# A change to a kernel

A Trainium2 kernel in raw Bass for eight cores. Each change is traced through the code before it is run; then its result is given, and at the end why.

## The inputs

From the reference program:

~~~python
D_MODEL = 1024
BATCH = 8
SEQ = 2048
DEPTH = 4
DEC_BATCH = 128
DEC_SEQ = 1
N_MIXERS = 2
EXPAND = 2
D_INNER = EXPAND * D_MODEL
A_EXPAND_RATIO = 128
A_HEADS = D_MODEL // A_EXPAND_RATIO
A_DK = A_EXPAND_RATIO
A_DV = D_INNER // A_HEADS
A_CHUNK = 64
B_CHUNK = 128
B_GROUPS = 8
B_DG = D_INNER // B_GROUPS
PLE_DIM = 256
N_A = (DEPTH + 1) // 2
N_B = DEPTH // 2
EPS = 1e-6
def setup_inputs(seed: int = 0) -> dict:
    key = jax.random.key(seed)
    ks = jax.random.split(key, 24)
    nrm = jax.random.normal
    f32 = jnp.float32
    return {
        "x_prompt": nrm(ks[0], (BATCH, SEQ, D_MODEL), f32),
        "x_sample": nrm(ks[1], (DEC_BATCH, DEC_SEQ, D_MODEL), f32),
        "state_hgrn": nrm(ks[2], (N_A, DEC_BATCH, A_HEADS, A_DK, A_DV), f32),
        "p_prompt": nrm(ks[3], (DEPTH, BATCH, SEQ, PLE_DIM), f32),
        "p_sample": nrm(ks[4], (DEPTH, DEC_BATCH, DEC_SEQ, PLE_DIM), f32),
        "norm_mix": 1.0 + 0.05 * nrm(ks[5], (DEPTH, D_MODEL), f32),
        "w_in_a": nrm(ks[6], (N_A, D_MODEL, 3 * D_INNER), f32) * D_MODEL ** -0.5,
        "lb_logits": nrm(ks[7], (N_A, A_HEADS * A_DK), f32),
        "gnorm_a": 1.0 + 0.05 * nrm(ks[8], (N_A, A_DV), f32),
        "w_out_a": nrm(ks[9], (N_A, D_INNER, D_MODEL), f32) * D_INNER ** -0.5,
        "w_in_b": nrm(ks[10], (N_B, D_MODEL, 3 * D_INNER), f32) * D_MODEL ** -0.5,
        "ln_v_g": 1.0 + 0.05 * nrm(ks[11], (N_B, D_INNER), f32),
        "ln_v_b": 0.02 * nrm(ks[12], (N_B, D_INNER), f32),
        "w_spatial": nrm(ks[13], (N_B, B_GROUPS, B_CHUNK, B_CHUNK), f32) * B_CHUNK ** -0.5,
        "b_spatial": 1.0 + 0.1 * nrm(ks[14], (N_B, B_GROUPS, B_CHUNK), f32),
        "w_out_b": nrm(ks[15], (N_B, D_INNER, D_MODEL), f32) * D_INNER ** -0.5,
        "norm_ple": 1.0 + 0.05 * nrm(ks[16], (DEPTH, D_MODEL), f32),
        "w_ple_gate": nrm(ks[17], (DEPTH, D_MODEL, D_MODEL), f32) * D_MODEL ** -0.5,
        "w_ple_proj": nrm(ks[18], (DEPTH, PLE_DIM, D_MODEL), f32) * PLE_DIM ** -0.5,
        "norm_final": 1.0 + 0.05 * nrm(ks[19], (D_MODEL,), f32),
    }
~~~

## The kernel

This version passes the check below. Parts that the changes do not touch are left out, as marked.

~~~python
from contextlib import ExitStack
import numpy as np
import concourse.bass as bass
import concourse.mybir as mybir
from concourse.bass_utils import run_bass_kernel_spmd
F32 = mybir.dt.float32
BF16 = mybir.dt.bfloat16
AF = mybir.ActivationFunctionType
ALU = mybir.AluOpType
NCORES = 8
NTOK = 2048
NS = 16
NT = NTOK + NS
EPS = 1e-6
PW = 1040
# ... lines 16 to 22 left out
def together(main, side):
    for k, st in enumerate(main):
        yield st
        yield from side.get(k, ())
def squares(u, kts):
    return [("nsq", u + (kt,)) for kt in kts]
# ... lines 29 to 52 left out
def both_norms(done, coming):
    side = end_of_norm(done)
# ... lines 55 to 57 left out
def ple_phase(i, p):
# ... lines 59 to 62 left out
    if p == 1:
        yield "out2", (i, p, 1)
# ... lines 65 to 76 left out
    yield from together([("ple", (i, p, 0, m)) for m in range(8)], side)
    if p == 1:
        yield "ple2", (i, p)
    yield from together([("ple", (i, p, 1, m)) for m in range(8)], both_norms(n0, n1))
# ... lines 81 to 87 left out
def mixer_a(i, p):
    def q_parts(n, b):
        c = (i, p, n)
        return [("qq", c + (b,)), ("qf", c + (b,)), ("qs", c + (b,)), ("qr", c + (b,)), ("qk", c + (b,))]
# ... lines 92 to 97 left out
    if p == 1:
# ... lines 99 to 101 left out
        yield "sprep", c0
    yield from qb[2:]
    outs = [("out", (i, p, 0, b, m)) for m in range(8) for b in range(2)]
    if p == 1:
        outs.append(("out2", (i, p, 0)))
    for h in range(8):
# ... lines 108 to 117 left out
        else:
            qa = [[st] for st in q_parts(h + 1, 0)]
            qb = [[st] for st in q_parts(h + 1, 1)]
# ... lines 121 to 134 left out
        if p == 1 and h > 0:
            seq += [("sfin", (i, p, h - 1)), ("tls", (i, p, h - 1))]
# ... lines 137 to 146 left out
        seq += [("rb", c + (1,)), ("tl", c + (0,))] + qa[4] + su[3] + qb[1] + [("ra", c + (3,))] + qb[2]
        if h >= 4 and not last:
            seq += out(1)
        seq += su[4] + so[1] + nv[0] + [("rb", c + (2,))] + qb[3] + su[5] + [("tp", c + (0,))] + nv[1] + su[6] + so[2] + [("rb", c + (3,)), ("tl", c + (1,))]
        seq += nv[2] + su[7] + qb[4]
        if p == 1 and not last:
            seq += [("q2", n), ("vz", n + (8,)), ("sprep", n)]
# ... lines 154 to 156 left out
    if p == 1:
        yield "sfin", (i, p, 7)
        yield "tls", (i, p, 7)
# ... lines 160 to 163 left out
def mixer_b(i, p):
# ... lines 165 to 184 left out
    if p == 1:
        outs.append(("out2", (i, p, 0)))
# ... lines 187 to 192 left out
    yield from together(uz(0) + uz(1), {0: [("bstat", (i, p))], 1: [("bln", (i, p, lt)) for lt in range(4)], 3: [("bln", (i, p, lt)) for lt in range(4, ntile(p))]})
    yield "w", (("wuz", i, p, 2), 0)
    for k in range(2, 16):
        for st in together(uz(k), {0: sp(k - 2)[0:1], 1: sp(k - 2)[1:]}):
            yield st
# ... lines 198 to 217 left out
ORDER = list(order())
def of(stage):
    return [a for st, a in ORDER if st == stage]
def build():
# ... lines 222 to 247 left out
    with es:
# ... lines 249 to 256 left out
        hT = sb("hT", [128, 8, PW])
# ... lines 258 to 263 left out
        C45 = sb("C45", [128, 2, 512])
        TG = [C45[:, 0, :], C45[:, 1, :]]
# ... lines 266 to 270 left out
        ring = [ps("pR%d" % t, [128, 512]) for t in range(4)]
# ... lines 272 to 337 left out
        def products():
            for st, a in ORDER:
                if st in ("qq", "qf", "q2", "vz", "out", "out2", "sprep", "su", "so", "bv", "uz2"):
                    yield (st,) + a
                elif st in ("ple", "ple2"):
                    yield ("g" + st,) + a
                    yield ("p" + st,) + a
                elif st == "uz":
                    yield ("u",) + a
                    yield ("z",) + a
                elif st == "bset" and a[2] == 1:
                    yield ("bc",) + a[:2] + (0,)
                    yield ("bc",) + a[:2] + (1,)
                elif st == "tps":
                    yield ("ts",) + a
                elif st == "nln":
# ... lines 354 to 358 left out
        s_e = [sem("bank%d_read" % t) for t in range(4)]
        def slot(key):
            return (R[key] - 1) % 4
        def read(key):
            return s_e[slot(key)], (R[key] - 1) // 4 + 1
        NRM = number(of("nln"))
        s_sq, s_add, s_rs, s_hn = sems("square", "squares_added", "rstd", "hn")
        PLE = number((st,) + a for st, a in ORDER if st in ("ple", "ple2"))
        s_h = sem("ple_added")
# ... lines 368 to 373 left out
        for key, t in of("w"):
# ... lines 375 to 378 left out
        def w_last(key):
# ... lines 380 to 384 left out
            if kind == "wo":
                return max(R["out", i, p, key[3], 1, key[4] * 4 + 3], R.get(("out2", i, p, key[3]), 0))
# ... lines 387 to 395 left out
        QB = number(of("qk"))
# ... lines 397 to 400 left out
        TR = number([(("k",) + a if st == "ktr" else ("og",) + a) for st, a in ORDER if st in ("ktr", "tp")])
# ... lines 402 to 406 left out
        OSS = number(x for st, a in ORDER for x in ([a[:3] + (2 * a[3],), a[:3] + (2 * a[3] + 1,)] if st == "rb" else [a + (8,)] if st == "sfin" else []))
        OG = number(x for st, a in ORDER for x in ([a] if st == "rb" else [a + (8,)] if st == "sfin" else []))
        TL = number(of("tl"))
        SU = number(of("su"))
        SO = number(of("so"))
        FS = number((st,) + a for st, a in ORDER if st in ("qf", "q2"))
# ... lines 413 to 434 left out
        BST = number(of("bstat"))
        LN = number(of("bln"))
        UZ = number((st,) + a for st, a in ORDER if st in ("uz", "uz2"))
        SP = number((st,) + a for st, a in ORDER if st in ("sp", "sps"))
# ... lines 439 to 449 left out
            def wait_ge(self, s, n):
                if n > self.past.get(s.num, 0):
                    self.h.wait_ge(s, n)
                    self.past[s.num] = n
# ... lines 454 to 456 left out
        def run(stages):
            for st, a in ORDER:
                if st in stages:
                    stages[st](*a)
        def cols(p, b):
            return 512 * b, 512
        def program_pe():
# ... lines 464 to 467 left out
            def bank(key):
                s, n = read(key)
                pe.wait_ge(s, n - 1)
                return ring[slot(key)]
# ... lines 472 to 479 left out
            def proj_q(st, off, i, p, h, b):
# ... lines 481 to 483 left out
                pp = bank((st, i, p, h, b))
# ... lines 485 to 573 left out
            def sprep(i, p, h):
                c = (i, p, h)
                pe.wait_ge(s_smp, 2 * SMP[c])
                pp = bank(("sprep",) + c)
# ... lines 578 to 607 left out
            def out2(i, p, g):
                if i % 2 == 0:
                    pe.wait_ge(*read(("ts", i, p, 4 * g + 3)))
                else:
                    pe.wait_ge(s_gs, SP["sps", i, p, 8 * g + 7])
                pp = bank(("out2", i, p, g))
# ... lines 614 to 620 left out
            def ple(i, p, b, m):
                key = ("wg", i, p, m // 4)
                w = wview(key, 512)
                wp = wview(("wp", i, p), 1024)
                w_ready(key)
                pp = bank(("gple", i, p, b, m))
                c0 = 512 * b
                for kt in range(8):
                    hn_ready("e", i, p, b, kt)
                    ins = mm(pp[:, :], lhsT=w[:, kt, (m % 4) * 128:(m % 4 + 1) * 128], rhs=hn[:, kt, c0:c0 + 512], start=(kt == 0), stop=(kt == 7))
                ins.then_inc(s_r, 1)
                w_ready(("wp", i, p))
                pe.wait_ge(d_p, 16 * (4 * p + i + 1))
                pp = bank(("pple", i, p, b, m))
                mm(pp[:, :], lhsT=wp[:, 0, m * 128:(m + 1) * 128], rhs=pTs[:, 0, c0:c0 + 512], start=True, stop=False)
                mm(pp[:, :], lhsT=wp[:, 1, m * 128:(m + 1) * 128], rhs=pTs[:, 1, c0:c0 + 512], start=False, stop=True).then_inc(s_r, 1)
            def ple2(i, p):
                wp = wview(("wp", i, p), 1024)
                hn_ready("e", i, p, 1)
                pp = bank(("gple2", i, p))
                for m in range(8):
                    w = wview(("wg", i, p, m // 4), 512)
                    for kt in range(8):
                        ins = mm(pp[:, 16 * m:16 * m + 16], lhsT=w[:, kt, (m % 4) * 128:(m % 4 + 1) * 128], rhs=hn[:, kt, 1024:1040], start=(kt == 0), stop=(kt == 7))
                ins.then_inc(s_r, 1)
                pp = bank(("pple2", i, p))
                for m in range(8):
                    for a in range(2):
                        ins = mm(pp[:, 16 * m:16 * m + 16], lhsT=wp[:, a, m * 128:(m + 1) * 128], rhs=pTs[:, a, 1024:1040], start=(a == 0), stop=(a == 1))
                ins.then_inc(s_r, 1)
# ... lines 651 to 697 left out
            run(dict(nln=nln, qq=qq, qf=qf, q2=q2, vz=vz, ktr=ktr, att=att, ra=ra, rb=rb, tp=tp, tps=tps, sprep=sprep, su=su, so=so, out=out, out2=out2,
                     ple=ple, ple2=ple2, bset=bset, bv=bv, uz=uz, uz2=uz2, sp=sp, sps=sps))
        def program_act():
            act = Q(nc.scalar)
            fn = nc.scalar.activation
            def done(key):
                act.wait_ge(*read(key))
            def nsq(kind, i, p, b, kt):
                n = NRM[kind, i, p, b]
                w = width(p, b)
                if kind == "e":
                    done(("out", i, p, 1, b, kt))
                    if w > 512:
                        done(("out2", i, p, 1))
                elif i == 0:
                    act.wait_ge(d_x[b][kt // 2], 16 * (p + 1))
                else:
                    act.wait_ge(s_h, PLE["ple", i - 1, p, b, kt])
                    if w > 512:
                        act.wait_ge(s_h, PLE["ple2", i - 1, p])
# ... lines 718 to 724 left out
                fn(out=t[:, 0:w], in_=hT[:, kt, 512 * b:512 * b + w], func=AF.Square).then_inc(s_sq, 1)
            def nln(kind, i, p, b):
# ... lines 727 to 732 left out
                fn(out=RS[:, 0:512], in_=ring[slot(key)][:, 0:512], func=AF.Ln, bias=EPS, scale=1.0).then_inc(s_e[slot(key)], 1)
                if w > 512:
                    k2 = ("n2",) + u
                    act.wait_ge(s_r, R[k2])
                    fn(out=RS[:, 512:528], in_=ring[slot(k2)][:, 0:16], func=AF.Ln, bias=EPS, scale=1.0).then_inc(s_e[slot(k2)], 1)
                    done(k2)
                done(key)
                fn(out=RS[:, 0:w], in_=RS[:, 0:w], func=AF.Exp, scale=-0.5).then_inc(s_rs, 1)
            def qq(i, p, h, b):
# ... lines 742 to 746 left out
                fn(out=xset(b)[0][:, :], in_=ring[slot(key)][:, :], func=AF.Silu).then_inc(s_e[slot(key)], 1)
            def qf(i, p, h, b):
# ... lines 749 to 758 left out
                fn(out=X[1][:, :], in_=ring[slot(key)][:, :], func=AF.Tanh, scale=0.5).then_inc(s_e[slot(key)], 1)
                done(key)
                j = i // 2
                fn(out=X[2][:, :], in_=X[1][:, :], func=AF.Identity, bias=lbv[:, 2, j, h:h + 1], scale=lbv[:, 1, j, h:h + 1]).then_inc(s_f, 1)
            def q2(i, p, h):
                c = (i, p, h)
                key = ("q2",) + c
                pp = ring[slot(key)]
                act.wait_ge(s_r, R[key])
                old = sample_before(c, 2)
                if old is not None:
                    act.wait_ge(*read(("su",) + old + (7,)))
                    act.wait_ge(s_qp, SMP[old])
                fn(out=qS[:, h % 2, :], in_=pp[:, 0:16], func=AF.Silu)
                if SMP[c] > 1:
                    act.wait_ge(s_f, FS[("q2",) + sample_before(c)])
                fn(out=tS[:, :], in_=pp[:, 16:32], func=AF.Tanh, scale=0.5).then_inc(s_e[slot(key)], 1)
                done(key)
                j = i // 2
                fn(out=fS[:, h % 2, :], in_=tS[:, :], func=AF.Identity, bias=lbv[:, 2, j, h:h + 1], scale=lbv[:, 1, j, h:h + 1]).then_inc(s_f, 1)
            def vz(i, p, h, lt):
# ... lines 780 to 782 left out
                if lt < 8:
                    if before(c) is not None:
                        act.wait_ge(s_og, OG[before(c) + (lt // 2,)])
                    fn(out=szh[:, lt, :], in_=ring[slot(key)][:, 256:512], func=AF.Silu).then_inc(s_e[slot(key)], 1)
                else:
                    if SMP[c] > 2:
                        act.wait_ge(s_og, OG[sample_before(c, 2) + (8,)])
                    fn(out=szs[:, h % 2, :], in_=ring[slot(key)][0:16, 256:512], func=AF.Silu).then_inc(s_e[slot(key)], 1)
# ... lines 791 to 796 left out
            def state_copy(c, t):
# ... lines 798 to 807 left out
                fn(out=Sb[:, t % NSB, :], in_=Sf[:, h % 2, :], func=AF.Copy, scale=mch[:, h % 2, t:t + 1]).then_inc(s_sb, 1)
            def state_end(c, t):
                i, p, h = c
                if t == 0 and p == 0:
                    act.wait_ge(d_sp[h % 2], 16 * (state_turn(c) - 1))
                if c + (t,) in SBN:
                    act.wait_ge(s_sb, SBN[c + (t,)])
                act.wait_ge(s_u, U[c + (t,)])
                fn(out=Sf[:, h % 2, :], in_=Sx[:, t % 2, :], func=AF.Copy, scale=lch[:, h % 2, t:t + 1]).then_inc(s_st, 1)
            def ra(i, p, h, j):
                c = (i, p, h)
                if j == 0 and p == 1:
                    state_copy(c, 0)
                for t in (2 * j, 2 * j + 1):
                    state_end(c, t)
                    if t < 7:
                        state_copy(c, t + 1)
            def rb(i, p, h, j):
                c = (i, p, h)
                act.wait_ge(s_o, RB[c + (j,)])
                if before(c) is not None:
                    act.wait_ge(s_tr, TR[("og",) + before(c) + (j // 2,)])
                    act.wait_ge(s_re, TL[before(c) + (j // 2,)] - 2)
                for e in range(2):
                    lt = 2 * j + e
                    fn(out=og[:, lt, :], in_=pO[:, 256 * e:256 * e + 256], func=AF.Square, scale=1.0 / 16.0, accum_out=ssq[:, h % 2, lt:lt + 1]).then_inc(s_ss, 1)
            def sfin(i, p, h):
                c = (i, p, h)
                done(("so",) + c + (3,))
                if SMP[c] > 1:
                    act.wait_ge(s_r, R[("ts",) + sample_before(c)])
                fn(out=ogs[:, :], in_=osb[:, :], func=AF.Square, scale=1.0 / 16.0, accum_out=ssq[0:16, h % 2, 8:9]).then_inc(s_ss, 1)
            def su(i, p, h, g):
                a = (i, p, h, g)
                n = SU[a]
                act.wait_ge(d_in[pair_tile(a)], 16 * pair_turn(a))
                if n > 4:
                    old = sus[n - 5]
                    act.wait_ge(s_r, R[("so",) + old[:3] + (old[3] // 2,)])
                s0 = (2 * g) % 8
                nc.scalar.copy(out=snb[:, s0:s0 + 2, :], in_=ssm[pair_tile(a)][:, :, :]).then_inc(s_sn, 1)
            def tp(i, p, h, q):
                c = (i, p, h)
                j = i // 2
                act.wait_ge(s_tr, TR[("og",) + c + (q,)])
                if i == 0 and p == 1:
                    act.wait_ge(d_y, 32)
                for e in range(2):
                    ins = fn(out=gT[:, 2 * h + e, q * 512:(q + 1) * 512], in_=pTr[:, e * 512:(e + 1) * 512], func=AF.Copy, scale=csb[:, C_GN + j * 2 + e:C_GN + j * 2 + e + 1])
                ins.then_inc(s_trd, 1)
            def tps(i, p, h):
                c = (i, p, h)
                j = i // 2
                key = ("ts",) + c
                act.wait_ge(s_r, R[key])
                pp = ring[slot(key)][:, 0:16].bitcast(BF16)
                for e in range(2):
                    ins = fn(out=gT[:, 2 * h + e, 1024:1040], in_=pp[:, 16 * e:16 * e + 16], func=AF.Copy, scale=csb[:, C_GN + j * 2 + e:C_GN + j * 2 + e + 1])
                ins.then_inc(s_e[slot(key)], 1)
            def gate(st, a, n):
                key = ("g" + st,) + a
# ... lines 869 to 875 stand in the diff
                gate("ple2", a, 128)
            def bv(i, p, vc, lt):
                key = ("bv", i, p, vc, lt)
                k = BV[key[1:]]
                M = 128 if lt < 8 else 16
                t = TG[k % 2]
                act.wait_ge(s_r, R[key])
                act.wait_ge(s_h, PLE["ple2", i - 1, p] if p == 1 else PLE["ple", i - 1, p, 1, 7])
                act.wait_ge(s_b0, BL[i, p])
                act.wait_ge(s_vr, k - 2)
                act.wait_ge(s_g2, k - 1)
                fn(out=t[0:M, :], in_=ring[slot(key)][0:M, :], func=AF.Gelu_apprx_tanh, accum_out=st1[0:M, lt, vc:vc + 1]).then_inc(s_e[slot(key)], 1)
                done(key)
                fn(out=junkB[0:M, :], in_=t[0:M, :], func=AF.Square, accum_out=st2[0:M, lt, vc:vc + 1]).then_inc(s_g2, 1)
            def uz(i, p, k, b):
                n = UZ["uz", i, p, k, b]
                ku, kz = ("u", i, p, k, b), ("z", i, p, k, b)
                tu, tz = (C[0], C[1]) if n % 2 == 0 else (C[2], C[3])
                act.wait_ge(s_r, R[ku])
                act.wait_ge(s_gz, n - 2)
                fn(out=tu[:, :], in_=ring[slot(ku)][:, :], func=AF.Gelu_apprx_tanh).then_inc(s_e[slot(ku)], 1)
                act.wait_ge(s_r, R[kz])
                fn(out=tz[:, :], in_=ring[slot(kz)][:, :], func=AF.Tanh, scale=0.5).then_inc(s_tz, 1)
            def uz2(i, p, k):
                n = UZ["uz2", i, p, k]
                key = ("uz2", i, p, k)
                tu, tz = (C[0], C[1]) if n % 2 == 0 else (C[2], C[3])
                act.wait_ge(s_r, R[key])
                act.wait_ge(s_gz, n - 2)
                fn(out=tu[:, 0:16], in_=ring[slot(key)][:, 0:16], func=AF.Gelu_apprx_tanh)
                fn(out=tz[:, 0:16], in_=ring[slot(key)][:, 16:32], func=AF.Tanh, scale=0.5).then_inc(s_tz, 1)
            nrm = of("nln")
            sus = of("su")
            act.wait_ge(s_setup, 1)
            fn(out=lbv[:, 0, 1, :], in_=lbv[:, 0, 1, :], func=AF.Sigmoid).then_inc(s_lb, 1)
            run(dict(nsq=nsq, nln=nln, qq=qq, qf=qf, q2=q2, vz=vz, ktr=ktr, ra=ra, rb=rb, sfin=sfin, su=su, tp=tp, tps=tps, ple=ple, ple2=ple2, bv=bv, uz=uz, uz2=uz2))
        def program_dve():
            dve = Q(nc.vector)
            tt = nc.vector.tensor_tensor
            stt = nc.vector.scalar_tensor_tensor
            ts = nc.vector.tensor_scalar
            cp = nc.vector.tensor_copy
            X_AX = mybir.AxisListType.X
            def done(key):
                dve.wait_ge(*read(key))
            def nsq(kind, i, p, b, kt):
                if kt < 4:
                    return
                n = NRM[kind, i, p, b]
                w = width(p, b)
                dve.wait_ge(s_sq, 8 * (n - 1) + kt + 1)
                dve.wait_ge(s_add, 7 * (n - 1) + kt - 1)
                tt(out=SQ[0][:, 0:w], in0=SQ[0][:, 0:w], in1=SQ[1 + kt % 2][:, 0:w], op=ALU.add).then_inc(s_add, 1)
            def nhn(kind, i, p, b, q):
                n = NRM[kind, i, p, b]
                w = width(p, b)
                wbase = {"m": C_NMIX + 8 * i, "e": C_NPLE + 8 * i, "f": C_NFIN}[kind]
                dst = yst if kind == "f" else hn
                dve.wait_ge(s_rs, n)
                for kt in (2 * q, 2 * q + 1):
                    stt(out=dst[:, kt, 512 * b:512 * b + w], in0=hT[:, kt, 512 * b:512 * b + w], scalar=csb[:, wbase + kt:wbase + kt + 1],
                        in1=RS[:, 0:w], op0=ALU.mult, op1=ALU.mult).then_inc(s_hn, 1)
            def qs(i, p, h, b):
                c = (i, p, h)
                n = QS[c + (b,)]
                X = xset(b)
                dve.wait_ge(s_f, FS[("qf",) + c + (b,)])
                dve.wait_ge(s_scan, n - 1)
                if h == 0 and b == 0:
                    nc.vector.memset(ssq[:, :, :], 1.0)
# ... lines 946 to 949 left out
                nc.vector.tensor_tensor_scan(out=X[1][:, :], data0=X[2][:, :], data1=d1[:, :], initial=0.0, op0=ALU.mult, op1=ALU.max).then_inc(s_scan, 1)
            def halves(t):
                return t[:, :].rearrange("p (c a t) -> p c a t", a=2, t=64)
            def qr(i, p, h, b):
# ... lines 954 to 966 left out
                tt(out=first, in0=first, in1=mi[:, b, :].unsqueeze(2).to_broadcast([128, 4, 64]), op=ALU.mult).then_inc(s_m2, 1)
                dve.wait_ge(s_m2, n)
                nc.vector.reciprocal(out=X[3][:, :], in_=X[1][:, :]).then_inc(s_rec, 1)
            def qk(i, p, h, b):
# ... lines 971 to 977 left out
                stt(out=ktil[:, 512 * b:512 * b + 512], in0=X[2][:, :], scalar=-1.0, in1=X[3][:, :], op0=ALU.add, op1=ALU.mult).then_inc(s_kk, 1)
            def q2(i, p, h):
# ... lines 980 to 983 left out
                if old is not None:
                    dve.wait_ge(s_r, R[("sprep",) + old])
                ts(out=kkS[:, h % 2, :], in0=fS[:, h % 2, :], scalar1=-1.0, scalar2=1.0, op0=ALU.mult, op1=ALU.add).then_inc(s_smp, 1)
                dve.wait_ge(s_smp, 2 * k - 1)
                if prev is not None:
                    dve.wait_ge(s_r, R[("sprep",) + prev])
                    dve.wait_ge(s_qp, k - 1)
                tt(out=qk16[:, :], in0=qS[:, h % 2, :], in1=kkS[:, h % 2, :], op=ALU.mult).then_inc(s_smp, 1)
                tt(out=qf16[:, :], in0=qS[:, h % 2, :], in1=fS[:, h % 2, :], op=ALU.mult).then_inc(s_qf, 1)
# ... lines 993 to 995 left out
                tt(out=Qp[:, :, :], in0=qf16[:, :].unsqueeze(2).to_broadcast([128, 16, 16]), in1=id16, op=ALU.mult).then_inc(s_qp, 1)
            def vz(i, p, h, lt):
# ... lines 998 to 1001 left out
                if lt < 8:
                    if prev is not None:
                        dve.wait_ge(s_o, RB[prev + (lt // 2,)])
                    cp(out=vh[:, lt, :], in_=ring[slot(key)][:, 0:256]).then_inc(s_vc, 1)
                else:
                    if SMP[c] > 1:
                        dve.wait_ge(s_r, R[("su",) + sample_before(c) + (7,)])
                        done(("so",) + sample_before(c) + (0,))
                    cp(out=vs[:, :], in_=ring[slot(key)][0:16, 0:256]).then_inc(s_vc, 1)
            def att(i, p, h, b):
# ... lines 1012 to 1015 left out
                tt(out=attm[:, 4 * b:4 * b + 4, :], in0=pAtt[:, :].rearrange("p (t c) -> p t c", c=128), in1=maskA.unsqueeze(1).to_broadcast([128, 4, 128]), op=ALU.mult).then_inc(s_am, 1)
            def ra(i, p, h, j):
# ... lines 1018 to 1020 left out
                for e in range(2):
# ... lines 1022 to 1029 left out
                    if t == 0 and p == 0:
                        ts(out=dst, in0=pd, scalar1=-1.0, scalar2=None, op0=ALU.mult).then_inc(s_u, 1)
                    else:
                        if t == 0:
                            dve.wait_ge(d_sl[h % 2], 16 * ((SMP[c] + 1) // 2))
                        stt(out=dst, in0=Sf[:, h % 2, :], scalar=mch[:, h % 2, t:t + 1], in1=pd, op0=ALU.mult, op1=ALU.subtract).then_inc(s_u, 1)
            def rb(i, p, h, j):
                c = (i, p, h)
                dve.wait_ge(s_ss, OSS[c + (2 * j + 1,)])
                done(("vz",) + c + (2 * j + 1,))
                tt(out=og[:, 2 * j:2 * j + 2, :], in0=pO[:, :].rearrange("p (t c) -> p t c", c=256), in1=szh[:, 2 * j:2 * j + 2, :], op=ALU.mult).then_inc(s_og, 1)
            def sprep(i, p, h):
                c = (i, p, h)
                key = ("sprep",) + c
                pp = ring[slot(key)]
                dve.wait_ge(s_r, R[key])
                dve.wait_ge(s_amk, SMP[c] - 1)
                cp(out=kkST[:, :], in_=pp[0:16, 0:128])
                if SMP[c] > 1:
                    done(("so",) + sample_before(c) + (0,))
                ts(out=qks[:, 0:1], in0=pp[0:16, 128:129], scalar1=1024.0, scalar2=None, op0=ALU.mult).then_inc(s_e[slot(key)], 1)
            def su(i, p, h, g):
                a = (i, p, h, g)
                key = ("su",) + a
                t = ssm[pair_tile(a)]
                dve.wait_ge(s_r, R[key])
                dve.wait_ge(s_sn, SU[a])
                for e in range(2):
                    s = 2 * g + e
                    ins = stt(out=t[:, e, :], in0=t[:, e, :], scalar=fS[:, h % 2, s:s + 1], in1=ring[slot(key)][:, 256 * e:256 * e + 256], op0=ALU.mult, op1=ALU.add)
                ins.then_inc(s_e[slot(key)], 1)
            def so(i, p, h, k):
                c = (i, p, h)
                key = ("so",) + c + (k,)
                pp = ring[slot(key)][0:16, 0:256]
                dve.wait_ge(s_r, R[key])
                if k == 0:
                    done(("sprep",) + c)
                    if SMP[c] > 1:
                        dve.wait_ge(s_og, OG[sample_before(c) + (8,)])
                    stt(out=osb[:, :], in0=vs[:, :], scalar=qks[:, 0:1], in1=pp, op0=ALU.mult, op1=ALU.add).then_inc(s_e[slot(key)], 1)
                else:
                    done(("so",) + c + (k - 1,))
                    tt(out=osb[:, :], in0=osb[:, :], in1=pp, op=ALU.add).then_inc(s_e[slot(key)], 1)
            def sfin(i, p, h):
                c = (i, p, h)
                dve.wait_ge(s_ss, OSS[c + (8,)])
                done(("vz",) + c + (8,))
                tt(out=ogs[:, :], in0=osb[:, :], in1=szs[:, h % 2, :], op=ALU.mult).then_inc(s_og, 1)
            def out(i, p, g, b, m):
                key = ("out", i, p, g, b, m)
                dve.wait_ge(s_r, R[key])
                if g == 1:
                    done(("out", i, p, 0, b, m))
                h_ = hT[:, m, 512 * b:512 * b + 512]
                tt(out=h_, in0=h_, in1=ring[slot(key)][:, :], op=ALU.add).then_inc(s_e[slot(key)], 1)
            def out2(i, p, g):
                key = ("out2", i, p, g)
                dve.wait_ge(s_r, R[key])
# ... lines 1089 to 1109 stand in the diff
                if part == 0:
                    dve.wait_ge(d_b[0], 16 * n)
                    nc.vector.memset(st1[:, :, :], 0.0)
                    nc.vector.memset(st2[:, :, :], 0.0)
                    tt(out=wsf, in0=wsf, in1=maskB.unsqueeze(1).to_broadcast([128, 8, 128]), op=ALU.mult).then_inc(s_b0, 1)
                    dve.wait_ge(s_b0, n)
                    cp(out=WmT[:, :, :], in_=wsf)
                elif part == 1:
                    for e in range(2):
                        key = ("bc", i, p, e)
                        dve.wait_ge(s_r, R[key])
                        ts(out=vo[1][:, 512 * e:512 * e + 512], in0=ring[slot(key)][:, :], scalar1=1024.0, scalar2=None, op0=ALU.mult).then_inc(s_e[slot(key)], 1)
                else:
                    done(("bc", i, p, 0))
                    done(("bc", i, p, 1))
                    dve.wait_ge(d_b[1], 16 * n)
                    dve.wait_ge(d_b[2], 16 * n)
                    for kt in range(16):
                        stt(out=Cc[:, kt, :], in0=Rr[:, kt // 2, :], scalar=csb[:, C_LNB + j * 16 + kt:C_LNB + j * 16 + kt + 1], in1=bsb[:, kt // 2, :], op0=ALU.mult, op1=ALU.add)
                    tt(out=Dg[:, :, :], in0=w00[:, :].unsqueeze(2).to_broadcast([16, 8, 16]),
                       in1=csb[0:16, C_ID:C_ID + 16].unsqueeze(1).to_broadcast([16, 8, 16]), op=ALU.mult).then_inc(s_bc, 1)
            def bv(i, p, vc, lt):
                key = ("bv", i, p, vc, lt)
                M = 128 if lt < 8 else 16
                t = TG[BV[key[1:]] % 2]
                done(key)
                if p == 1 and lt >= 7:
                    dve.wait_ge(s_bc, BL[i, p])
                    cp(out=vo[lt - 7][0:M, vc * 512:(vc + 1) * 512], in_=t[0:M, :])
                cp(out=vraw[0:M, lt, vc * 512:(vc + 1) * 512], in_=t[0:M, :]).then_inc(s_vr, 1)
            def bstat(i, p):
                nt = ntile(p)
                n = BST[i, p]
                dve.wait_ge(s_g2, BV[i, p, 3, nt - 1])
                nc.vector.tensor_reduce(out=mr[:, 0, 0:nt], in_=st1[:, 0:nt, :], axis=X_AX, op=ALU.add)
                nc.vector.tensor_reduce(out=mr[:, 1, 0:nt], in_=st2[:, 0:nt, :], axis=X_AX, op=ALU.add).then_inc(s_mt, 1)
                dve.wait_ge(s_mt, 3 * n - 2)
                ts(out=mr[:, 0:2, 0:nt], in0=mr[:, 0:2, 0:nt], scalar1=1.0 / 2048.0, scalar2=None, op0=ALU.mult).then_inc(s_mt, 1)
                dve.wait_ge(s_mt, 3 * n - 1)
                tt(out=mr[:, 2, 0:nt], in0=mr[:, 0, 0:nt], in1=mr[:, 0, 0:nt], op=ALU.mult).then_inc(s_mt, 1)
                dve.wait_ge(s_mt, 3 * n)
                tt(out=mr[:, 2, 0:nt], in0=mr[:, 1, 0:nt], in1=mr[:, 2, 0:nt], op=ALU.subtract).then_inc(s_mv, 1)
            def bln(i, p, lt):
                M = 128 if lt < 8 else 16
                dve.wait_ge(s_mp, 2 * BST[i, p])
                dve.wait_ge(s_vr, BV[i, p, 3, lt])
                v = vraw[0:M, lt, :]
                ts(out=v, in0=v, scalar1=mr[0:M, 0, lt:lt + 1], scalar2=mr[0:M, 3, lt:lt + 1], op0=ALU.subtract, op1=ALU.mult).then_inc(s_vn, 1)
            def cv(i, p, q):
                n = CV[i, p, q]
                cs = slice(512 * q, 512 * q + 512)
                dve.wait_ge(d_ln[0], 16 * n)
                dve.wait_ge(s_vr, BV[i, p, 3, 8])
                for oi in range(2):
                    M = 128 if oi == 0 else 16
                    v = vo[oi][0:M, cs]
                    stt(out=v, in0=v, scalar=mr[0:M, 0, 7 + oi:8 + oi], in1=lnr[0][0:M, :], op0=ALU.subtract, op1=ALU.mult).then_inc(s_cva, 1)
                dve.wait_ge(s_cva, 2 * n)
                dve.wait_ge(d_ln[1], 16 * n)
                for oi in range(2):
                    M = 128 if oi == 0 else 16
                    v = vo[oi][0:M, cs]
                    stt(out=v, in0=v, scalar=mr[0:M, 3, 7 + oi:8 + oi], in1=lnr[1][0:M, :], op0=ALU.mult, op1=ALU.add).then_inc(s_cvb, 1)
            def gate_uz(n, kz, off, c0, w, k, i, p):
# ... lines 1174 to 1176 left out
                stt(out=t, in0=t, scalar=1.0, in1=ring[slot(kz)][:, off:off + w], op0=ALU.add, op1=ALU.mult).then_inc(s_e[slot(kz)], 1)
                done(kz)
                if p == 1 and k == 8:
                    dve.wait_ge(d_cv, 128 * (i // 2 + 1))
                stt(out=gT[:, k, c0:c0 + w], in0=t, scalar=0.5, in1=tu[:, 0:w], op0=ALU.mult, op1=ALU.mult).then_inc(s_gz, 1)
            def uz(i, p, k, b):
                done(("u", i, p, k, b))
# ... lines 1184 to 1186 left out
            def sp(i, p, k, q):
                n = SP["sp", i, p, k, q]
                psp, tsp = (pAtt, pO)[q], TG[q]
# ... lines 1190 to 1193 left out
                stt(out=tsp.rearrange("p (t x) -> p t x", x=128), in0=psp[:, :].rearrange("p (t x) -> p t x", x=128),
                    scalar=csb[:, C_LNG + j * 16 + k:C_LNG + j * 16 + k + 1], in1=Cc[:, k, :].unsqueeze(1).to_broadcast([128, 4, 128]),
                    op0=ALU.mult, op1=ALU.add).then_inc(s_spe, 1)
                dve.wait_ge(s_spe, n)
                dve.wait_ge(s_gz, UZ["uz", i, p, k, q])
                g = gT[:, k, q * 512:(q + 1) * 512]
                tt(out=g, in0=tsp, in1=g, op=ALU.mult).then_inc(s_gs, 1)
            def sps(i, p, k):
                n = SP["sps", i, p, k]
                j = i // 2
                t = TG[0][:, 0:16]
                dve.wait_ge(s_sp, n)
                dve.wait_ge(s_gs, n - 1)
                stt(out=t, in0=pD[:, 0:16], scalar=csb[:, C_LNG + j * 16 + k:C_LNG + j * 16 + k + 1],
                    in1=Cc[:, k, 0:1].to_broadcast([128, 16]), op0=ALU.mult, op1=ALU.add).then_inc(s_spe, 1)
                dve.wait_ge(s_spe, n)
                dve.wait_ge(s_gz, UZ["uz2", i, p, k])
                g = gT[:, k, 1024:1040]
                tt(out=g, in0=t, in1=g, op=ALU.mult).then_inc(s_gs, 1)
            dve.wait_ge(d_c, 16)
            cp(out=identb[:, :], in_=ident_f).then_inc(s_cst, 1)
            nc.vector.memset(half[:, :], -0.5)
            nc.vector.memset(lbv[:, 0, 0, :], 0.0)
            tt(out=lbv[:, 0, 1, :], in0=csb[:, C_LBL + 8:C_LBL + 16], in1=csb[:, C_LBL:C_LBL + 8], op=ALU.subtract).then_inc(s_setup, 1)
            dve.wait_ge(s_lb, 1)
            ts(out=lbv[:, 1, :, :], in0=lbv[:, 0, :, :], scalar1=-0.5, scalar2=0.5, op0=ALU.mult, op1=ALU.add).then_inc(s_setup, 1)
            ts(out=lbv[:, 2, :, :], in0=lbv[:, 0, :, :], scalar1=0.5, scalar2=0.5, op0=ALU.mult, op1=ALU.add).then_inc(s_setup, 1)
            nc.vector.memset(pAtt[:, :], 0.0).then_inc(s_setup, 1)
            run(dict(nsq=nsq, nhn=nhn, qs=qs, qr=qr, qk=qk, q2=q2, vz=vz, att=att, ra=ra, rb=rb, sprep=sprep, su=su, so=so, sfin=sfin,
                     out=out, out2=out2, ple=ple, ple2=ple2, bset=bset, bv=bv, bstat=bstat, bln=bln, cv=cv, uz=uz, uz2=uz2, sp=sp, sps=sps))
        def program_pool():
            pool = Q(nc.gpsimd)
            tt = nc.gpsimd.tensor_tensor
            ts = nc.gpsimd.tensor_scalar
            def w(key, t):
                kind, i, p = key[:3]
                j = i // 2
                if W_BEFORE[key] is not None:
                    pool.wait_ge(s_r, w_last(W_BEFORE[key]))
                if kind == "wp":
                    n = 4 * p + i
                    if n:
                        last = ((i - 1) % 4, p if i else 0)
                        pool.wait_ge(s_r, w_last(("wp",) + last))
                    c0, nc_ = p * 1024, PW if p == 1 else 1024
                    nc.gpsimd.dma_start(out=pTs[:, :, 0:nc_], in_=pTd[i, :, :, c0:c0 + nc_]).then_inc(d_p, 16)
                src = {"wq": lambda: WAQF[j, key[3]], "wv": lambda: WAVZ[j, key[3]], "wo": lambda: WO[i, key[3], key[4]], "wp": lambda: WP[i],
                       "wg": lambda: WG[i, key[3]], "wbv": lambda: WBV[j, key[3]], "wuz": lambda: WBUZ[j, key[3]]}[kind]()
                nc.gpsimd.dma_start(out=wsl[t][:, :], in_=src.rearrange("p a c -> p (a c)")).then_inc(d_w[t], 16)
            def nsq(kind, i, p, b, kt):
                if kt == 0 or kt > 3:
                    return
                n = NRM[kind, i, p, b]
                w_ = width(p, b)
                pool.wait_ge(s_sq, 8 * (n - 1) + kt + 1)
                pool.wait_ge(s_add, 7 * (n - 1) + kt - 1)
                tt(out=SQ[0][:, 0:w_], in0=SQ[0][:, 0:w_], in1=SQ[1 + kt % 2][:, 0:w_], op=ALU.add).then_inc(s_add, 1)
            def qk(i, p, h, b):
                c = (i, p, h)
                n = QB[c + (b,)]
                X = xset(b)
                pool.wait_ge(s_m2, QR[c + (b,)])
                pool.wait_ge(*read(("qq",) + c + (b,)))
# ... lines 1257 to 1262 stand in the diff
                if SMP[c] > 1:
                    pool.wait_ge(s_r, R[("su",) + sample_before(c) + (7,)])
                tt(out=Am, in0=kkST[:, :].unsqueeze(1).to_broadcast([16, 16, 128]), in1=csb[0:16, C_ID:C_ID + 16].unsqueeze(2).to_broadcast([16, 16, 128]), op=ALU.mult).then_inc(s_amk, 1)
            def tl(i, p, h, q):
                c = (i, p, h)
                n = TL[c + (q,)]
                r = rr[:, 4 * q:4 * q + 4]
                pool.wait_ge(s_ss, OSS[c + (4 * q + 3,)])
                pool.wait_ge(s_on, n - 1)
                ts(out=r, in0=ssq[:, h % 2, 4 * q:4 * q + 4], scalar1=EPS, scalar2=None, op0=ALU.add).then_inc(s_re, 1)
                pool.wait_ge(s_re, n)
                tt(out=r, in0=r, in1=half[:, 0:4], op=ALU.pow).then_inc(s_rp, 1)
                pool.wait_ge(s_rp, n)
                pool.wait_ge(s_og, OG[c + (2 * q + 1,)])
                o = og[:, 4 * q:4 * q + 4, :]
                tt(out=o, in0=o, in1=r.unsqueeze(2).to_broadcast([128, 4, 256]), op=ALU.mult).then_inc(s_on, 1)
            def tls(i, p, h):
                c = (i, p, h)
                n = SMP[c]
                r = rr[0:16, 8:9]
                pool.wait_ge(s_ss, OSS[c + (8,)])
                pool.wait_ge(s_og, OG[c + (8,)])
                pool.wait_ge(s_ons, n - 1)
                ts(out=r, in0=ssq[0:16, h % 2, 8:9], scalar1=EPS, scalar2=None, op0=ALU.add).then_inc(s_res, 1)
                pool.wait_ge(s_res, 2 * n - 1)
                tt(out=r, in0=r, in1=half[0:16, 0:1], op=ALU.pow).then_inc(s_res, 1)
                pool.wait_ge(s_res, 2 * n)
                ts(out=ogs[:, :], in0=ogs[:, :], scalar1=r, scalar2=None, op0=ALU.mult).then_inc(s_ons, 1)
            def bstat(i, p):
                n = BST[i, p]
                nt = ntile(p)
                pool.wait_ge(s_mv, n)
                ts(out=mr[:, 2, 0:nt], in0=mr[:, 2, 0:nt], scalar1=EPS, scalar2=None, op0=ALU.add).then_inc(s_mp, 1)
# ... lines 1296 to 1302 stand in the diff
                if p == 1:
                    sp.wait_ge(s_hn, 8 * NRM["f", 4, 0, k])
                w = width(p, k)
                for q in range(4):
                    nc.sync.dma_start(out=hT[:, 2 * q:2 * q + 2, 512 * k:512 * k + w], in_=xT[:, 2 * q:2 * q + 2, 1024 * p + 512 * k:1024 * p + 512 * k + w]).then_inc(d_x[k][q], 16)
            def nhn(kind, i, p, b, q):
                if kind != "f" or q != 3:
                    return
                w = width(p, b)
                sp.wait_ge(s_hn, 8 * NRM[kind, i, p, b])
                nc.sync.dma_start(out=yT[:, :, 1024 * p + 512 * b:1024 * p + 512 * b + w], in_=yst[:, :, 512 * b:512 * b + w]).then_inc(d_y, 16)
            def pair_load(n):
                i, p, h, g = sus[n - 1]
                t, turn = pair_tile(sus[n - 1]), pair_turn(sus[n - 1])
                sp.wait_ge(d_so[t], 16 * (turn - 1))
                nc.sync.dma_start(out=ssm[t][:, :, :], in_=st_in[i // 2, h, :, 2 * g:2 * g + 2, :]).then_inc(d_in[t], 16)
            def stl(i, p):
                n = SU[i, p, 0, 0]
                if i:
                    sp.wait_ge(s_hn, 8 * NRM["m", i, p, 0])
                for e in range(NSM - 1):
                    pair_load(n + e)
            def q2(i, p, h):
                c = (i, p, h)
                if i and h == 0:
                    sp.wait_ge(s_hn, 8 * NRM["m", i, p, 0])
                sp.wait_ge(d_sp[h % 2], 16 * (state_turn(c) - 1))
                nc.sync.dma_start(out=Sf[:, h % 2, :], in_=sp_out[i // 2, h, :, :]).then_inc(d_sl[h % 2], 16)
            def ra(i, p, h, j):
                if j == 3:
                    sp.wait_ge(s_st, U[i, p, h, 7])
                    nc.sync.dma_start(out=sp_out[i // 2, h, :, :], in_=Sf[:, h % 2, :]).then_inc(d_sp[h % 2], 16)
            def su(i, p, h, g):
                a = (i, p, h, g)
                n = SU[a]
                if n + NSM - 1 <= len(sus) and sus[n + NSM - 2][0] == i:
                    pair_load(n + NSM - 1)
                sp.wait_ge(*read(("su",) + a))
                t = pair_tile(a)
                nc.sync.dma_start(out=ss_out[i // 2, h, :, 2 * g:2 * g + 2, :], in_=ssm[t][:, :, :]).then_inc(d_so[t], 16)
            def bld(i, p):
                j = i // 2
                n = BL[i, p]
                sp.wait_ge(s_r, R["gple", i - 1, p, 0, 0])
                for t in range(2):
                    sp.wait_ge(d_sp[t], 16 * state_turn((i - 1, p, 6 + t)))
                if p == 1:
                    last = SU[i - 1, 1, 7, 7]
                    for t in range(NSM):
                        sp.wait_ge(d_so[t], 16 * max(pair_turn(a) for a in sus if SU[a] <= last and pair_tile(a) == t))
                nc.sync.dma_start(out=wsf, in_=wspT[j, :, :, :]).then_inc(d_b[0], 16)
                nc.sync.dma_start(out=vo[0][:, 1024:2048], in_=bspr[j, :].partition_broadcast(128)).then_inc(d_b[1], 16)
                nc.sync.dma_start(out=w00[:, :], in_=w00r[j, :].partition_broadcast(16)).then_inc(d_b[2], 16)
            def rows(n):
                i, p, q = cvs_[n - 1]
                cs = slice(512 * q, 512 * q + 512)
                nc.sync.dma_start(out=lnr[0], in_=lnraw[i // 2, 0, cs].partition_broadcast(128)).then_inc(d_ln[0], 16)
                nc.sync.dma_start(out=lnr[1], in_=lnraw[i // 2, 1, cs].partition_broadcast(128)).then_inc(d_ln[1], 16)
            def bstat(i, p):
                if p == 1:
# ... lines 1363 to 1383 left out
            run(dict(x=x, nhn=nhn, stl=stl, q2=q2, ra=ra, su=su, bld=bld, bstat=bstat, cv=cv, final=final))
# ... lines 1385 to 1390 left out
def _prep(inputs):
# ... lines 1392 to 1427 left out
    shared = dict(cst=cst, lnraw=lnraw, wspT=wspT, bspr=bspr, w00r=w00r, WAQF=WAQF, WAVZ=WAVZ, WO=WO, WBV=WBV, WBUZ=WBUZ, WG=WG, WP=WP)
    xp = f(inputs["x_prompt"]); xs = f(inputs["x_sample"])
    pp = f(inputs["p_prompt"]); psm = f(inputs["p_sample"])
    st = f(inputs["state_hgrn"])
    maps = []
    for c in range(NCORES):
# ... lines 1434 to 1437 left out
        sti = f(st[:, 16 * c:16 * c + 16].transpose(0, 2, 3, 1, 4))
        m = dict(shared)
        m.update(xT=xT, pT=pT, st_in=sti)
# ... lines 1441 to 1466 left out
~~~

## The check

Each version is built for the chip and then run in the instruction-level simulator with its race detector on. The run must end, and the outputs must be finite and agree with the reference within bounds. A version can fail by a data race, a semaphore race, a deadlock, NaN or inf, wrong values, a read of memory that it has not written, or a refusal by the build. The simulator fills memory that was never written with NaN and refuses most reads of bytes that still belong to an earlier tile. The race detector takes semaphore waits and drains, with what follows from them, as order. Queue order serves between TensorE's matmuls and transposes, except in the row-tile case below; on another engine it does not order a compute instruction's write after an earlier compute instruction's read, whatever the distance. It also counts as data races, when nothing orders them, two engines on one PSUM bank and 32-partition quadrant, reads included; two matmuls from different row tiles of one tiling mode into one bank and quadrant; and two Pool instructions in which different Q7 cores both read or both write the same 16 partitions, the cores being counted from each operand's start partition. A wait on an engine's compute instruction covers its earlier compute instructions. Most reads of SBUF or PSUM bytes last written under another tensor's name are refused, padding included.

## Change 1, to the kernel above

~~~diff
--- before.py
+++ after.py
@@ -869,7 +869,7 @@
                 k = PLE[(st,) + a]
                 act.wait_ge(s_r, R[key])
                 act.wait_ge(s_h, k - 2)
-                fn(out=TG[k % 2][:, 0:n], in_=ring[slot(key)][:, 0:n], func=AF.Tanh, scale=0.5).then_inc(s_e[slot(key)], 1)
+                fn(out=TG[k % 2][:, 0:n], in_=ring[slot(key)][:, 0:n], func=AF.Sigmoid).then_inc(s_e[slot(key)], 1)
             def ple(*a):
                 gate("ple", a, 512)
             def ple2(*a):
@@ -1089,21 +1089,16 @@
                 if g == 1:
                     done(("out2", i, p, 0))
                 tt(out=hT[:, :, 1024:1040], in0=hT[:, :, 1024:1040], in1=ring[slot(key)][:, 0:128].rearrange("p (m s) -> p m s", s=16), op=ALU.add).then_inc(s_e[slot(key)], 1)
-            def gated(st, a, n, h_):
+            def gated(st, a, n):
                 kg, kp = ("g" + st,) + a, ("p" + st,) + a
-                k = PLE[(st,) + a]
-                t = TG[k % 2][:, 0:n]
+                t = TG[PLE[(st,) + a] % 2][:, 0:n]
                 done(kg)
                 dve.wait_ge(s_r, R[kp])
-                stt(out=t, in0=t, scalar=1.0, in1=ring[slot(kp)][:, 0:n], op0=ALU.add, op1=ALU.mult).then_inc(s_e[slot(kp)], 1)
-                done(kp)
-                if st == "ple2":
-                    t = t.rearrange("p (m s) -> p m s", s=16)
-                stt(out=h_, in0=t, scalar=0.5, in1=h_, op0=ALU.mult, op1=ALU.add).then_inc(s_h, 1)
+                tt(out=t, in0=t, in1=ring[slot(kp)][:, 0:n], op=ALU.mult).then_inc(s_e[slot(kp)], 1)
             def ple(i, p, b, m):
-                gated("ple", (i, p, b, m), 512, hT[:, m, 512 * b:512 * b + 512])
+                gated("ple", (i, p, b, m), 512)
             def ple2(i, p):
-                gated("ple2", (i, p), 128, hT[:, :, 1024:1040])
+                gated("ple2", (i, p), 128)
             def bset(i, p, part):
                 j = i // 2
                 n = BL[i, p]
@@ -1257,6 +1252,20 @@
                 if before(c) is not None:
                     pool.wait_ge(s_o, RB[before(c) + (2 * b + 1,)])
                 tt(out=qtil[:, 512 * b:512 * b + 512], in0=X[0][:, :], in1=X[1][:, :], op=ALU.mult).then_inc(s_qt, 1)
+            def gated(st, a, t, h_):
+                pool.wait_ge(*read(("p" + st,) + a))
+                pool.wait_ge(s_h, PLE[(st,) + a] - 1)
+                if st == "ple2":
+                    pool.wait_ge(*read(("out2", a[0], a[1], 1)))
+                else:
+                    pool.wait_ge(*read(("out", a[0], a[1], 1) + a[2:]))
+                tt(out=h_, in0=h_, in1=t, op=ALU.add).then_inc(s_h, 1)
+            def ple(i, p, b, m):
+                a = (i, p, b, m)
+                gated("ple", a, TG[PLE[("ple",) + a] % 2], hT[:, m, 512 * b:512 * b + 512])
+            def ple2(i, p):
+                t = TG[PLE["ple2", i, p] % 2][:, 0:128].rearrange("p (m s) -> p m s", s=16)
+                gated("ple2", (i, p), t, hT[:, :, 1024:1040])
             def sprep(i, p, h):
                 c = (i, p, h)
                 pool.wait_ge(*read(("sprep",) + c))
@@ -1296,7 +1305,7 @@
                 pool.wait_ge(s_mp, 2 * n - 1)
                 tt(out=mr[:, 3, 0:nt], in0=mr[:, 2, 0:nt], in1=half[:, 0:nt], op=ALU.pow).then_inc(s_mp, 1)
             pool.wait_ge(s_setup, 4)
-            run(dict(w=w, nsq=nsq, qk=qk, sprep=sprep, tl=tl, tls=tls, bstat=bstat))
+            run(dict(w=w, nsq=nsq, ple=ple, ple2=ple2, qk=qk, sprep=sprep, tl=tl, tls=tls, bstat=bstat))
         def program_sp():
             sp = Q(nc.sync)
             def x(p, k):
~~~

### Trace

1. The diff, hunk by hunk.
 - ACT `gate`: `Tanh, scale=0.5` becomes `Sigmoid`. It reads a ring bank and writes `TG[k % 2]` (the two halves of `C45`); its waits on `s_r` and `s_h >= k - 2` are unchanged.
 - DVE `gated`: two `stt` become one in-place `tt` on `TG`, which increments `s_e`. `done(kp)` and the `hT` update with its `s_h` increment are gone.
 - DVE `ple`, `ple2`: one argument fewer.
 - Pool gains `gated`, `ple`, `ple2`: waits on `s_e` and `s_h`, then `hT += TG`, incrementing `s_h`.
 - Pool `run`: `ple` and `ple2` are added to the stage table.

2. Values. The old path gave t = tanh(g/2), then (t+1)*p, then 0.5*that + h. Since 0.5*(tanh(g/2)+1) = sigmoid(g), the new path h + sigmoid(g)*p is the same number. `Sigmoid` is already used on `lbv`. The Trainium skill gives sigmoid a small ulp budget (ScalarE: Activation LUTs), far below anything that would matter here. No factor 0.5 is lost.

3. Operands. The DVE `tt` takes one SBUF tensor and one PSUM bank, and writes SBUF. The Pool `tt` takes `hT` and `TG` only, both SBUF, so the skill's PSUM rule that GpSimd cannot access PSUM is kept. Shapes for `ple`: `hT[:, m, 512*b:...]` is [128,512] and so is `TG`. For `ple2`: `TG[...][:, 0:128]` viewed with s=16 is [128,8,16], as is `hT[:, :, 1024:1040]`. All start at partition 0, so each Q7 core keeps its own 16 partitions.

4. `TG` rotation. First trip, k=1: ACT writes `TG[1]` with no `s_h` wait. DVE waits `done(kg)` and `s_r`, multiplies in place and increments `s_e`. Pool waits `read(("pple",...))`, adds, and `s_h` becomes 1. k=2 uses `TG[0]`. At k=3 ACT rewrites `TG[1]` only after `s_h >= 1`, which is Pool's read at k=1. That Pool read itself followed the DVE write. On the last trip of a half, m=7, the same distance of two holds. At 17 stages per layer when p=1, the parity simply continues through `PLE`.

5. `s_h` as a semaphore. Its printed increments are now only Pool's. Pool waits `s_h >= PLE - 1` before each add, so the values rise one by one in stage order. The wait also orders each Pool add after the preceding one.
 ACT's `nsq` waits `PLE["ple", i-1, p, b, kt]`, which still names the add for tile kt, and `PLE["ple2", ...]` for the wide half.

6. Does Pool write `hT` before its older accessors finish? DVE `out` (g=1) wrote the tile; Pool waits for `read(("out", a[0], a[1], 1) + a[2:])`, that is ("out", i, p, 1, b, m), and for `("out2", i, p, 1)` in `ple2`. Both keys are in `products()`.
 DVE `nhn` of the "e" norm read the tile. PE needs its `hn` before gple, so it precedes the DVE `tt`; a wait on that `tt` covers earlier DVE instructions. ACT's squares of the "e" norm precede the gate on ACT, and the chain ACT, DVE, Pool covers them. Those orders are complete.

7. Do later accessors of `hT` still follow the write, now that DVE is not the writer? DVE `nhn` of layer i+1 waits `s_rs`, which ACT increments after all eight squares, whose `nsq` waited `s_h` up to ple(b,7), and `ple2` where w > 512. DVE `out` of layer i+1 waits `s_r` of a product whose `gT` comes from that same `hn`, so it follows too.
 The "f" norm goes through `nsq` with i=4 and the same wait. SP's reload of `hT` for p=1 waits `s_hn` of the "f" norm, later still. Nothing in printed code depends on DVE order alone for `hT`.

8. `TG` after the phase: `bv` on ACT. At p=0 it waits `PLE["ple", i-1, 0, 1, 7]`, the last add. At p=1 it waits only `PLE["ple2", i-1, 1]`, and the printed order puts `ple2` before the eight ple(1,m). Are the Pool reads at m=6 and m=7 uncovered? Formerly `s_b0`, a DVE increment, could also cover the DVE reads; it does not cover Pool.
 ACT's own queue bears on it: the norm of half 1 has squares `nsq("m", i, 1, 1, kt)`, and kt=7 waits `s_h >= PLE["ple", i-1, 1, 1, 7]`. The phase interleaves `both_norms(n0, n1)` with ple(1,m), so those squares are placed in the ple phase, ahead of `mixer_b`'s `bv`. Lines 55 to 57 and 81 to 87 are left out. For lt of 4 and more, `bv` needs half 1's `hn` in any case, so it follows that wait. On the printed shape the early `bv` is behind nsq 7 on ACT.

9. Other users of `C45`. `sp` and `sps` write `TG` on DVE in `mixer_b`, after the `bv` of that layer. The next ple gate follows through `gT`, `out` and the "e" norm. Any further alias of `C45` lies in left-out lines.

10. Can Pool's new blocking stop the machine? All engines walk the same `ORDER`. Pool's `ple` waits on DVE's same stage, which needs ACT's gate and PE's products, whose `wg` and `wp` loads come from `w` stages. ACT's gate at k waits for Pool at k-2, an earlier stage. Pool's `nsq` adds wait for squares that wait for Pool adds; the old ACT already had to find ple(kt) before nsq(kt), so the order is backward.
 A `w` placed ahead of a product that it waits for, with Pool adds between, would close a loop. Pool already carried `nsq` adds through the same phase under the same `w` stages. The positions of `w` in the ple phase are left out, and the printed `w` of `mixer_b` sits after the products of its predecessors.

11. Ring banks. pple is freed by the DVE `tt`, one increment as before; gple by ACT, as before. Dropping `done(kp)` removes only the order between the two old `stt`, and the second no longer exists. The `s_e` counts are unchanged, and Pool's waits are on values that PE's `bank` wait keeps in turn.

12. Weighing. Values, shapes, `hT` orders and `TG` rotation all close by printed waits. The riskiest new access is Pool's read of `TG` at ple(1,6) and ple(1,7) against ACT's first `bv` write at p=1, closed by ACT's `nsq` wait on `PLE["ple", i-1, p, 1, 7]`, with its exact place in left-out lines. The forecast is a run that ends with right values.

Verdict before the run: it passes the check (chance of passing: 80 in 100).

### Result

The version failed with a data race.

~~~text
RaceCondition: Single-core race (core 0)
WRITE(C45) without proper synchronization with prior op READ(C45) which is Pool instruction #499, but this WRITE is only synchronized with Pool instructions through #498.
Prior Instruction I-33826 :  PL TensorTensor out=[dt.float32@hT_set+7792:[[8320, 128], [1, 512]]] in=[dt.float32@hT_set+7792:[[8320, 128], [1, 512]], dt.float32@C45_set+512:[[1024, 128], [1, 512]]] op=AluOpType.add  update:S[ple_added]++1
Current Instruction I-22263 : ACT Activation out=[dt.float32@C45_set+512:[[1024, 128], [1, 512]], dt.float32@st1_set:[[36, 128], [1, 1]]] in=[dt.float32@pR1_set:[[512, 128], [1, 512]], 0, 1, 0] func=ActivationFunctionType.Gelu_apprx_tanh  update:S[bank1_read]++1
~~~

## Trying a fix

Step 8 raised this overlap, then closed it by a wait that does not come in time. Pool #499 adds at `hT` offset 7792 = 7 * 1040 + 512, so it is half 1, m=7, and reads `TG[1]` (`C45` offset 512). At p=1 after layer 0 its number is 64 + 8 + 1 + 8 = 81, odd. The first `bv` there is number 65, also odd, so ACT's Gelu writes `TG[1]`. Its `s_h` wait names only `ple2`, number 73, and ACT is ordered only through #498. The square with kt=7, which waits for 81, likely stands after this `bv` in left-out lines. Formerly `s_b0`, a DVE increment, covered the DVE read; moving the `hT` add to Pool removed that cover. `bv` itself must wait for the last add at both p: it is the overwriting instruction.

~~~diff
--- before.py
+++ after.py
@@ -881,5 +881,5 @@
                 t = TG[k % 2]
                 act.wait_ge(s_r, R[key])
-                act.wait_ge(s_h, PLE["ple2", i - 1, p] if p == 1 else PLE["ple", i - 1, p, 1, 7])
+                act.wait_ge(s_h, PLE["ple", i - 1, p, 1, 7])
                 act.wait_ge(s_b0, BL[i, p])
                 act.wait_ge(s_vr, k - 2)
~~~

The wait rises from 73 to 81 in the first such layer and from 107 to 115 in the second, and includes `ple2`, since Pool raises `s_h` in stage order. The awaited add depends on earlier ACT gates, so no loop should close; p=0 already waits in this form. What remains is an alias of `C45` in left-out lines, used in `mixer_a` at p=1, or another order that DVE once supplied. Neither shows in printed code. Chance of passing: 86 in 100.

The patched version passed the check.

The run confirms that the raised wait closes the reported race and that nothing else trips the check; the patched version was not run on a chip. It cures the fault and gives up only the overlap of early `bv` with Pool's last adds. "Formerly `s_b0` ... covered" is likely, not shown: the place of `bset` is left out. "`bv` itself must wait" is too strong: an earlier ACT wait for the same count would serve.

## Why change 1 failed

A write needs an order after every earlier read of the same bytes, and a wait on a counter covers only the stages up to its count. `ple_phase` yields `ple2` before the eight `("ple", (i, p, 1, m))`, so the `ple2` count leaves those adds open. Before the change the last reader of `TG` was DVE's `stt`, and the `s_b0` wait, a DVE increment, likely covered it.

A chip could be harmed: the Trainium skill (Architecture — The Big Picture) says that engines run in parallel and synchronize only through semaphores, and that unsynced access to one memory is a real hazard. Whether a wrong value appears there was not run.

The trace in hindsight. Step 8 went wrong. It reached the exact pair, saw that `ple2` precedes the eight adds and that `s_b0` "does not cover Pool", then closed with "On the printed shape the early `bv` is behind nsq 7 on ACT." No printed line places `nsq("m", i, 1, 1, 7)` ahead of the first `bv`. That square can only run after the last add, and `bv` at `lt` 0 uses rows of half 0, so nothing in its data needs it.

The printed waits of `bv` sufficed to keep the question open: `s_r`, `s_h` at the `ple2` count, `s_b0`, `s_vr`, `s_g2`. No printed wait among them counts Pool's add at m=7; the gate at m=7 itself asks only for `k - 2`, the add at m=5. The p=0 arm of the same line asks for `("ple", ..., 1, 7)`, which showed the contrast, and the patched version uses it for both p.

Step 12 repeated this unproven closure as the line that protects the access.

To carry over. When the last reader of a shared buffer moves from one engine to another, recheck every later writer's waits: a wait on the old engine's semaphore may no longer cover it, and a wait for a middle stage of the counter must be recounted against the stage that now reads last.
